# A change to a kernel

A Trainium2 kernel in raw Bass. Each change is traced through the code before it is run; then its result is given, and at the end why.

## The inputs

From the reference program:

~~~python
D_MODEL = 1024
BATCH = 1
SEQ = 1024
DEPTH = 1
PLE_DIM = 256
BLOCK = 128
EPS = 1e-6
ROPE_THETA = 10000.0
RET_HEADS = 4
RET_DK = 128
RET_DV = 128
RET_QKW = RET_HEADS * RET_DK
RET_VW = RET_HEADS * RET_DV
SGU_GROUPS = 4
SGU_GROUP_CH = 128
SGU_WIDTH = SGU_GROUPS * SGU_GROUP_CH
ATT_HEADS = 8
ATT_KV_HEADS = 2
ATT_DH = 64
ATT_GROUP = ATT_HEADS // ATT_KV_HEADS
ATT_QW = ATT_HEADS * ATT_DH
ATT_KVW = ATT_KV_HEADS * ATT_DH
WINDOW = 128
NEG_INF = -1e30
PEER_HEADS = 8
PEER_KEYS = 128
PEER_EXPERTS = PEER_KEYS * PEER_KEYS
PEER_QDIM = 256
PEER_TOPK = 16
IN_WIDTHS = (RET_QKW, RET_QKW, RET_VW, RET_VW,
             SGU_WIDTH, SGU_WIDTH,
             ATT_QW, ATT_KVW, ATT_KVW,
             D_MODEL, D_MODEL, D_MODEL)
D_IN = sum(IN_WIDTHS)
kernel_name = 'hybrid_retention_sgu_swa_peer_encoder'
_drawn_inputs = setup_inputs
def setup_inputs(seed: int = 0) -> dict:
    key = jax.random.key(seed)
    ks = jax.random.split(key, 26)
    nrm = lambda k, shp, sc: jax.random.normal(k, shp, jnp.float32) * sc
    gain = lambda k, shp: 1.0 + 0.05 * jax.random.normal(k, shp, jnp.float32)
    base_decay = jnp.log(2.0 ** (5.0 + jnp.arange(RET_HEADS, dtype=jnp.float32)) - 1.0)
    return {
        'x': nrm(ks[0], (BATCH, SEQ, D_MODEL), 1.0),
        'p': nrm(ks[1], (DEPTH, BATCH, SEQ, PLE_DIM), 1.0),
        'norm_mix': gain(ks[2], (DEPTH, D_MODEL)),
        'w_in': nrm(ks[3], (DEPTH, D_MODEL, D_IN), D_MODEL ** -0.5),
        'ret_decay': base_decay[None, None, :] + nrm(ks[4], (DEPTH, 2, RET_HEADS), 0.1),
        'ret_norm': gain(ks[5], (DEPTH, RET_VW)),
        'sgu_ln_g': gain(ks[6], (DEPTH, SGU_WIDTH)),
        'sgu_ln_b': nrm(ks[7], (DEPTH, SGU_WIDTH), 0.05),
        'sgu_w': nrm(ks[8], (DEPTH, SGU_GROUPS, BLOCK, BLOCK), BLOCK ** -0.5),
        'sgu_b': 1.0 + nrm(ks[9], (DEPTH, SGU_GROUPS, BLOCK), 0.1),
        'att_q_norm': gain(ks[10], (DEPTH, ATT_DH)),
        'att_k_norm': gain(ks[11], (DEPTH, ATT_DH)),
        'att_sink': nrm(ks[12], (DEPTH, ATT_HEADS), 0.5),
        'w_proj_ret': nrm(ks[13], (DEPTH, RET_VW, D_MODEL), RET_VW ** -0.5),
        'w_proj_sgu': nrm(ks[14], (DEPTH, SGU_WIDTH, D_MODEL), SGU_WIDTH ** -0.5),
        'w_proj_att': nrm(ks[15], (DEPTH, ATT_QW, D_MODEL), ATT_QW ** -0.5),
        'w_out': nrm(ks[16], (DEPTH, D_MODEL, D_MODEL), D_MODEL ** -0.5),
        'norm_ffn': gain(ks[17], (DEPTH, D_MODEL)),
        'peer_wq': nrm(ks[18], (DEPTH, D_MODEL, PEER_HEADS * PEER_QDIM), D_MODEL ** -0.5),
        'peer_keys': nrm(ks[19], (DEPTH, PEER_HEADS, 2, PEER_KEYS, PEER_QDIM // 2), (PEER_QDIM // 2) ** -0.5),
        'peer_u': nrm(ks[20], (DEPTH, PEER_EXPERTS, D_MODEL), D_MODEL ** -0.5),
        'peer_v': nrm(ks[21], (DEPTH, PEER_EXPERTS, D_MODEL), PEER_HEADS ** -0.5),
        'norm_ple': gain(ks[22], (DEPTH, D_MODEL)),
        'ple_gate': nrm(ks[23], (DEPTH, D_MODEL, D_MODEL), D_MODEL ** -0.5),
        'ple_proj': nrm(ks[24], (DEPTH, PLE_DIM, D_MODEL), PLE_DIM ** -0.5),
    }
def setup_inputs(seed=0):
    import zlib
    import numpy as np
    out = dict(_drawn_inputs(seed))
    spreads = {}
    factors = {'att_q_norm': 6.827, 'att_k_norm': 6.717, 'att_sink': 8.0, 'norm_ple': 6.931}
    for name, (base, spread) in spreads.items():
        noise = np.random.default_rng([zlib.crc32(name.encode()), seed]).standard_normal(out[name].shape)
        drawn = base * np.exp(spread * noise) if base else spread * noise
        out[name] = __import__('jax').numpy.asarray(drawn.astype(out[name].dtype))
    for name, factor in factors.items():
        out[name] = (out[name] * factor).astype(out[name].dtype)
    return out
~~~

## The kernel

This version passes the check below. Parts that the changes do not touch are left out, as marked.

~~~python
from contextlib import ExitStack
import numpy as np
import concourse.bass as bass
from concourse import mybir
from concourse.alu_op_type import AluOpType as ALU
F32 = mybir.dt.float32
BF16 = mybir.dt.bfloat16
U32 = mybir.dt.uint32
ACT = mybir.ActivationFunctionType
AX = mybir.AxisListType
P = 128
S, D = 1024, 1024
T = S // P
DC = D // P
assert DC == T
EPS = 1e-6
RH, RD = 4, 128
RW = RH * RD
G, GC = 4, 128
AH, AKV, AD = 8, 2, 64
AW, AKW = AH * AD, AKV * AD
WIN = 3 * P
NEG = -1e30
PH, PK, PC, TOPK = 8, 128, 128, 16
NSEL = PH * TOPK
CAND = TOPK * TOPK
PLE = 256
HB = 512
KEPT = 3
# ... lines 30 to 36 stand in the diff
    def new(self, nc, name):
        self.taken.append((name, nc.alloc_semaphore(name)))
        return self.taken[-1][1]
    def prime(self, nc):
        for name, semaphore in self.taken:
            if not name.rstrip("0123456789").endswith(("_in", "_step")):
                nc.gpsimd.sem_inc(semaphore, FIRST)
        nc.all_engine_barrier()
    def clear(self, nc):
        nc.clear_and_free_semaphores([semaphore for _, semaphore in self.taken])
        nc.all_engine_barrier()
        self.taken = []
class Order:
    def __init__(self, eng, sem):
        self.eng, self.sem, self.n = eng, sem, 0
    def __call__(self, ins):
        ins.then_inc(self.sem, 1)
        self.n += 1
        self.eng.wait_ge(self.sem, self.n)
    def hold(self):
        self.eng.sem_inc(self.sem, 1)
        self.n += 1
    def turn(self):
        self.hold()
        self.eng.sem_clear(self.sem)
        self.n = 0
def ring(eng, ins, sem, value):
    ins.then_inc(sem, 1)
    eng.wait_ge(sem, value + FIRST)
def wide(ap, n):
    return ap.unsqueeze(2).to_broadcast([ap.shape[0], ap.shape[1], n])
def over(ap, n):
    return ap.unsqueeze(1).to_broadcast([ap.shape[0], n, ap.shape[1]])
def matmuls(pe, out, pairs):
    for n, (lhsT, rhs) in enumerate(pairs):
        last = pe.matmul(out, lhsT, rhs, start=(n == 0), stop=(n == len(pairs) - 1))
# ... lines 73 to 139 left out
        pb = lambda n, s: ctx.enter_context(nc.psum_tensor("k_" + n, s, F32))
# ... lines 141 to 333 left out
def branches_stage(nc, A, R, X):
    Q_A, Q_R, G_R = (n * HB for n in range(KEPT))
    with ExitStack() as ctx:
        sem = lambda n: R["semaphores"].new(nc, "b_" + n)
        sb = lambda n, s: ctx.enter_context(nc.sbuf_tensor("b_" + n, s, F32))
        pb = lambda n: ctx.enter_context(nc.psum_tensor("b_" + n, [P, HB], F32))
# ... lines 340 to 402 left out
        def _(pe):
# ... lines 404 to 437 left out
            def tile(t, before):
# ... lines 439 to 482 left out
                for out, done, left, right in ((p5, "inner_done", st, lambda hs: v[:, hs]), (p6, "cross_b_done", qt, lambda hs: R["state_b"][:, t + 1, hs]),
                                               (p7, "cross_f_done", qt, lambda hs: R["state_f"][:, t, hs])):
                    if out is p6:
                        pe.wait_ge(Z["states_ready"], 1 + FIRST)
                    if out is p7:
# ... lines 488 to 608 left out
                to(dve.tensor_reduce(small[:, 16:20], hv(tb[:]), AX.X, ALU.add), "ss_ready")
                masked(t, (4, 5))
                masked(t, (6, 7))
                step(dve.tensor_reduce(att[:, 0:AH], sc[:], AX.X, ALU.max))
                step(tt(att[:, 0:AH], att[:, 0:AH], R["sink"][:], ALU.max))
                step(tt(att[:, 3 * AH:4 * AH], R["sink"][:], att[:, 0:AH], ALU.subtract))
                to(dve.tensor_scalar(att[:, AH:2 * AH], att[:, 0:AH], -1.0, None, ALU.mult), "max_ready")
                dve.wait_ge(Z["rms_ready"], t + 1 + FIRST)
                step(dve.reciprocal(small[:, 20:24], small[:, 20:24]))
                dve.wait_ge(Z["silu_ready"], t + 1 + FIRST)
                step(tt(hv(tb[:]), hv(silu[:]), wide(small[:, 20:24], RD), ALU.mult))
                to(tt(ta[:], ta[:], tb[:], ALU.mult), "yr_ready")
            sb_ = lambda n: hv(R["state_b"][:, n, :])
            step(dve.memset(R["state_b"][:, T, :], 0.0))
            for t in range(T - 2, -1, -1):
                step(tt(hv(ta[:]), sb_(t + 2), wide(R["decays"][:, 32 + RH:32 + 2 * RH], RD), ALU.mult))
                last = tt(sb_(t + 1), sb_(t + 1), hv(ta[:]), ALU.add)
                if t:
                    step(last)
            ring(dve, last, Z["states_ready"], 1)
            dve.wait_ge(gain_in, 16)
            tiles(dve, tile)
            keep_retained(T - 1)
            keep_probs(T - 1, range(AH))
            attended(T - 1)
GROUPS = ((0, 1), (2, 3, 4), (5, 6, 7))
PAIRS = T * NSEL // 2
HEAD_PAIRS = TOPK // 2
RING = 4
CHUNK = 2048
UNITS = 6
DIAGS = 3
TENSOR_ROWS = 2 * ((1, 3, 5, 7),) + 3 * ((1, 3, 5, 6, 7),) + 3 * ((1, 2, 3, 5, 6, 7),)
ACCS = 3
SPARE = len(GROUPS[0])
PLE_TILES = ((0, 1), (2, 3, 4, 5, 6, 7))
# ... lines 645 to 651 stand in the diff
        self.n_pa, self.n_pb, self.chunk, self.n_chunks = n_pa, n_pb, chunk, n_chunks
        self.pa, self.pb = (), ()
        self.g, self.i, self.n, self.half, self.j, self.y, self.t = g, i, n, half, j, y, t
class Plan:
    def __init__(self):
        self.jobs, self.chunks, self.last_job = [], [], {}
        self.n_y = 0
        self.of = {}
        self.group(0)
        self.group(1)
        self.ple(PLE_TILES[0])
        self.group(2)
        self.ple(PLE_TILES[1])
        self.place()
        self.count()
        self.searches()
    def add(self, key, kind, us, pa=0, pb=0, chunk=None, n_chunks=0, **at):
        job = Job(kind, us, key, pa, pb, chunk, n_chunks, **at)
        self.jobs.append(job)
        self.of[(kind, *key)] = job
        return job
    def count(self):
        self.jobs.sort(key=lambda job: job.slot)
        self.at = [[] for _ in range(self.n_slots)]
        n_pa = n_pb = 0
        for job in self.jobs:
            job.pa, n_pa = tuple(range(n_pa, n_pa + job.n_pa)), n_pa + job.n_pa
            job.pb, n_pb = tuple(range(n_pb, n_pb + job.n_pb)), n_pb + job.n_pb
            for k in range(job.n_chunks):
                self.last_job[job.chunk + k] = job
            self.at[job.slot].append(job)
        self.tails, self.heads = ([[] for _ in range(self.n_slots)] for _ in range(2))
        for job in self.jobs:
            if job.head is not None and job.head < job.slot:
                self.tails[job.slot].append(job)
# ... lines 687 to 689 left out
    def take(self, source, *indices):
        first = len(self.chunks)
        self.chunks += [(source, n) for n in indices]
        return first
    def group(self, g):
        tiles = GROUPS[g]
        k = len(tiles)
        for kind, first in (("vs", 0), ("us", 2)):
            c = self.take("w_late", first, first + 1)
# ... lines 699 to 715 left out
        for half in range(2):
# ... lines 717 to 762 left out
    def place(self):
        slot, used = 0, 0.0
        jobs = iter([job for job in self.jobs if job.t is None])
        for job in jobs:
# ... lines 767 to 774 left out
        for key, after in OPENING:
            self.of[key].slot = slot + after
        self.first = slot + 6
        rest = [job for job in jobs if job.slot is None]
        us, at = 0.0, float(self.first)
        of_group = [sum(job.us for job in rest if job.g == g) for g in range(len(GROUPS))]
        rate = [PROLOGUE_US] + [0.0] * (len(GROUPS) - 1)
        begin = self.first + of_group[0] / PROLOGUE_US
        for g in range(1, len(GROUPS)):
            end = self.first + GROUPS[g][0] * NSEL // 2 - 2 * HEAD_PAIRS - 8
            rate[g] = of_group[g] / (end - begin)
            begin = self.first + len(PLE_TILES[0]) * NSEL // 2 + 8
        for job in rest:
            if job.g == 2:
                at = max(at, float(begin))
            at = max(at, float(self.earliest(job)))
            if job.n_chunks == 2:
                job.head = int(at)
                at += job.us / 2 / rate[job.g]
                job.slot = int(at)
                at += job.us / 2 / rate[job.g]
            else:
                job.slot = int(at)
                at += job.us / rate[job.g]
        self.end = self.first + PAIRS
        self.n_slots = self.end + 12
        self.place_ple()
    def ple(self, tiles):
        c = self.take("w_late", 34, 35, 36, 37)
        for t in tiles:
            self.add((t,), "hturn", 1.8, pb=2, t=t)
            for half in range(2):
                self.add((t, half), "pproj", 1.8, pb=1, t=t, half=half)
            for half in range(2):
                self.add((t, half), "pgate", 6.9, pa=1, chunk=c + 2 * half, n_chunks=2, t=t, half=half)
    def place_ple(self):
        free = 0
        for t in range(T):
            queries = [job.slot for job in self.jobs if job.kind == "query" and job.g <= (t not in PLE_TILES[0]) + 1]
# ... lines 814 to 820 stand in the diff
    def searches(self):
        self.order = [(t, h) for t in range(T) for h in range(PH)]
        self.parts, self.part_slot = [[] for _ in range(self.n_slots)], {}
        ready = lambda q: self.of["scored", self.order[q][0], self.order[q][1] // 2].slot + 1
        def put(slot, q, part):
            assert slot >= ready(q), (slot, q, ready(q))
            self.parts[slot].append((q, part))
            self.part_slot[q, part] = slot
        for q in range(2):
            for part, after in enumerate((-2, -2, -2, -1)):
                put(self.first + after + q, q, part)
        for q in range(2, T * PH):
            for part, after in enumerate((3, 4, 5, 7)):
                put(self.first + (q - 2) * HEAD_PAIRS + after, q, part)
def late_stage(nc, A, R, X):
    plan = Plan()
    with ExitStack() as ctx:
        sem = lambda n: R["semaphores"].new(nc, "l_" + n)
        sb = lambda n, s, d=F32: ctx.enter_context(nc.sbuf_tensor("l_" + n, s, d))
        psum = lambda n, s: ctx.enter_context(nc.psum_tensor("l_" + n, s, F32))
        K, K0 = max(len(g) for g in GROUPS), len(GROUPS[0])
        rows = sb("rows", [P, SLOTS, 2 * D])
        ring_rest = sb("ring", [P, RING - 2, CHUNK])
        xt = R["xt"]
        yt = sb("yt", [P, 2 * K * RW])
        merged = sb("merged", [P, K, D])
        ht, o = sb("ht", [P, D]), sb("o", [P, D])
        xn, acc = sb("xn", [P, 2, D]), sb("acc", [P, ACCS, D])
        sgk = sb("sgk", [P, 2 * PH * PK])
        gain = sb("gain", [P, D])
        p_t = sb("p_t", [P, 2, 2, P])
        diag = [sb(f"diag{n}", [P, P]) for n in range(DIAGS)]
        s_in = sb("s_in", [P, 2, 2, PK])
        hot = sb("hot", [P, TOPK, 2, TOPK])
        top, top_at, top_f = sb("top", [P, 2, TOPK]), sb("top_at", [P, 2, TOPK], U32), sb("top_f", [P, 2, TOPK])
        best, best_at = sb("best", [P, 2, TOPK]), sb("best_at", [P, TOPK], U32)
# ... lines 857 to 865 left out
        pb = [psum(f"pb{n}", [P, HB]) for n in range(4)]
# ... lines 867 to 880 left out
        wide_chunk = lambda first, c: chunk(first + c // 4).rearrange("p (c n) -> p c n", c=4)[:, c % 4, :]
# ... lines 882 to 885 left out
        turned = lambda g, i: (ht, o, gain)[i][:] if GROUPS[g] is last else xt[:, i, :]
# ... lines 887 to 900 left out
        row_in = [sem(f"row{n}_in") for n in range(SLOTS)]
# ... lines 902 to 919 left out
        def freed_pb(eng, n):
            eng.wait_ge(pb_free[n % 4], n // 4 + 1)
        def loaded(eng, n):
            wait(eng, ring_in[n % RING], (n // RING + (n % RING >= 2)) * 16)
        def pair_of(s):
            g = s - plan.first
            return g if 0 <= g < PAIRS else None
        @block.sync
        def _(sp):
# ... lines 929 to 954 left out
            def load_mixing(g):
                if g == 1:
                    sp.wait_ge(pb_done, plan.of["score", 0, 4 * len(GROUPS[0]) - 1].pb[0] + 1)
                if g == 2:
                    sp.wait_ge(pb_done, plan.of["pproj", PLE_TILES[0][-1], 1].pb[0] + 1)
# ... lines 960 to 978 left out
            def load_xn(t):
# ... lines 980 to 982 left out
                wait(sp, dot_done, (t - 1) * NSEL)
# ... lines 984 to 994 left out
            def load_p(t):
                if t > 1:
                    sp.wait_ge(pb_done, plan.of["pproj", t - 2, 1].pb[0] + 1)
# ... lines 998 to 1003 left out
                load_chunk(n)
            load_mixing(0)
            sp.dma_start(b_mix[:], A["sgu_b_col"]).then_inc(b_mix_in, 16)
            load_group(0)
            sp.dma_start(gain[:], A["norm_ffn"].partition_broadcast(P)).then_inc(gain_in, 16)
            chunks_at, scores_at, normed_at = ([[] for _ in range(plan.n_slots)] for _ in range(3))
            for g, group in enumerate(GROUPS):
                for i in range(len(group) if 0 < g < len(GROUPS) - 1 else 0):
                    normed_at[plan.of["out", g, 1, i].slot + 3].append((g, i))
            for n in range(RING, len(plan.chunks)):
                chunks_at[plan.last_job[n - RING].slot].append(n)
            for q, (t, h) in list(enumerate(plan.order))[2:]:
                scores_at[max(plan.part_slot[q - 2, 2] if q > 1 else 0, plan.of["scored", t, h // 2].slot)].append(q)
            for s in range(plan.n_slots):
                for g in range(len(GROUPS)):
                    if s == plan.of["proj", g, 1, len(GROUPS[g]) - 1].slot:
                        load_branch(g, 2)
                    if s == plan.of["turn", g, len(GROUPS[g]) - 1].slot:
                        load_x(g)
                        load_keys(g)
                    if g and s == plan.of["score", g - 1, 4 * len(GROUPS[g - 1]) - 1].slot:
                        load_group(g)
                    if g and s == (plan.of["score", 0, 4 * len(GROUPS[0]) - 1] if g == 1 else plan.of["pproj", PLE_TILES[0][-1], 1]).slot + 1:
                        load_mixing(g)
                for g, i in normed_at[s]:
                    store_normed(g, i)
                for q in scores_at[s]:
                    load_scores(q)
                for t in range(K0, last[0]):
                    g = [n for n, group in enumerate(GROUPS) if t in group][0]
                    stored = plan.of["out", g, 1, GROUPS[g].index(t)].slot + 5
                    if s == max(stored, plan.first - 1 if t < 2 else plan.first + (t - 1) * NSEL // 2 + 1):
                        load_xn(t)
                    given = plan.of["pgate", t - ACCS, 1].slot + 4 if t >= ACCS else 0
                    if s == max(stored, plan.first - 1 if t < 2 else plan.first + (t - 1) * NSEL // 2 + 9, given):
                        load_h(t)
# ... lines 1040 to 1046 stand in the diff
                            store_half(t, half)
                for n in range(len(PLE_TILES)):
                    if s == plan.of["score", n + 1, 4 * len(GROUPS[n + 1]) - 1].slot + 1:
                        load_wp(n)
            for n in range(ACCS):
                sp.wait_ge(out_done[n], len(range(n, T, ACCS)) * 32)
        @block.gpsimd
        def _(pool):
            def row(r):
                c, n = divmod(r, TOPK)
                if n == 0:
                    pool.wait_ge(chosen, c + 1)
                    pool.tensor_copy(at[:, c % 2, :], expert[:, c % 3, :]).then_inc(at_ready, 1)
                    pool.wait_ge(at_ready, c + 1)
                if r >= SLOTS:
                    if on_tensor(r - SLOTS):
                        pool.wait_ge(acc2_done, n_pe(r - SLOTS) + 1)
                    else:
                        pool.wait_ge(acc_done, n_dve(r - SLOTS) + 1)
                pool.indirect_dma_start(out=rows[:, r % SLOTS, :], out_offset=None, in_=A["peer_uv"],
                                        in_offset=bass.IndirectOffsetOnAxis(ap=at[:, c % 2, n:n + 1], axis=0)).then_inc(row_in[r % SLOTS], 16)
            for r in range(T * NSEL):
                row(r)
            for k in range(SLOTS):
                pool.wait_ge(row_in[k], len(range(k, T * NSEL, SLOTS)) * 16)
        @block.tensor
        def _(pe):
            def into_pa(n):
                wait(pe, pa_free[n % 2], n // 2)
                return pa[n % 2]
            def into_pb(n):
                wait(pe, pb_free[n % 4], n // 4)
                return pb[n % 4]
            def turn8(job, x_c):
                for half in range(2):
                    out = into_pb(job.pb[half])
# ... lines 1083 to 1120 left out
            def proj(job):
# ... lines 1122 to 1124 left out
                if br == 1:
                    freed_pb(pe, plan.of["yst", job.g, job.i].pb[0])
# ... lines 1127 to 1132 left out
            def out(job, whole):
                for n in plan.of["turn", job.g, job.i].pb:
                    freed_pb(pe, n)
                last = head(job, into_pb(job.pb[0])[:], mt(job.i), whole)
                if whole:
                    last.then_inc(pb_done, 1)
            def out_rest(job):
                tail(job, pb[job.pb[0] % 4][:], mt(job.i)).then_inc(pb_done, 1)
            def turn_normed(job):
                pe.wait_ge(xs_ready, sum(len(group) for group in GROUPS[:job.g]) + job.i + 1)
                turn8(job, lambda c: scaled(job.g, job.i)[:, c * P:(c + 1) * P])
            def query(job, whole):
                for n in plan.of["xt", job.g, job.i].pb:
                    freed_pb(pe, n)
                last = head(job, into_pa(job.pa[0])[:], turned(job.g, job.i), whole)
                if whole:
                    last.then_inc(pa_done, 1)
            def query_rest(job):
                tail(job, pa[job.pa[0] % 2][:], turned(job.g, job.i)).then_inc(pa_done, 1)
            def turn_query(job):
                freed_pa(pe, query_of[job.y].pa[0])
                o = into_pb(job.pb[0])
                for c in range(4):
                    last = pe.transpose(o[:, c * P:(c + 1) * P], q_of(job.y)[:, c * P:(c + 1) * P], R["ident"][:])
                last.then_inc(pb_done, 1)
            def score(job):
                pe.wait_ge(keys_in, 16 * (job.g + 1))
                freed_pb(pe, qturn_of[job.y].pb[0])
                o = into_pb(job.pb[0])
                for c in range(4):
                    last = pe.matmul(o[:, c * P:(c + 1) * P], qt_of(job.y)[:, c * P:(c + 1) * P], keys[:, job.j * 4 + c, :], start=True, stop=True)
                last.then_inc(pb_done, 1)
            def turn_sum(job):
                pe.wait_ge(h2_ready, job.t + 1)
                turn8(job, lambda c: sum_of(job.t)[:, c * P:(c + 1) * P])
            def project(job):
                n = [n for n, tiles in enumerate(PLE_TILES) if job.t in tiles][0]
                pe.wait_ge(wp_in, (n + 1) * 16)
                pe.wait_ge(pt_in[job.t % 2], (job.t // 2 + 1) * 16)
# ... lines 1172 to 1181 stand in the diff
                pe.wait_ge(diag_ready, n_pe(r) + 1)
                if first:
                    wait(pe, h2_ready, r // NSEL)
                for half in range(2):
                    hs = slice(half * HB, (half + 1) * HB)
                    ins = pe.matmul(acc2[:, hs], diag[n_pe(r) % DIAGS][:], rows[:, r % SLOTS, D + half * HB:D + (half + 1) * HB], start=first, stop=last)
                ins.then_inc(acc2_done, 1)
            query_of = {job.y: job for job in plan.jobs if job.kind == "query"}
            qturn_of = {job.y: job for job in plan.jobs if job.kind == "qturn"}
            rests = {"vs": gate_rest, "us": gate_rest, "gate": gate_rest, "out": out_rest, "query": query_rest, "pgate": gate_product_rest}
            programs = {"vs": gate, "us": gate, "mix": mix, "yst": turn_gated, "gate": gate, "proj": proj, "turn": turn, "out": out, "xt": turn_normed, "query": query, "qturn": turn_query, "score": score,
                        "hturn": turn_sum, "pproj": project, "pgate": gate_product}
            for s in range(plan.n_slots):
                g = pair_of(s - 1)
                if g is not None:
                    for r in (2 * g, 2 * g + 1):
                        if on_tensor(r):
                            weigh(r)
                for job in plan.tails[s]:
                    rests[job.kind](job)
                for job, partly in plan.heads[s]:
                    if job.n_chunks == 2:
                        programs[job.kind](job, not partly)
                    else:
                        programs[job.kind](job)
        @block.scalar
        def _(act):
            order = Order(act, act_step)
            def gelu_gated(job):
                act.wait_ge(pa_done, job.pa[0] + 1)
                wait(act, h_out[job.i], (nth(job.g, job.i) - 1 - (job.i < K0)) * 16)
                act.activation(vg(job.i) if job.kind == "vs" else ug(job.i), pa[job.pa[0] % 2][:], ACT.Gelu).then_inc(pa_free[job.pa[0] % 2], 1)
            def deviation(g, i):
                act.wait_ge(var_ready, number(g, i) + 1)
                act.activation(mv[:, i, 2:3], mv[:, i, 1:2], ACT.Sqrt, scale=1.0, bias=R["eps"][:]).then_inc(std_ready, 1)
# ... lines 1217 to 1224 left out
            def sigmoid_gate(job):
# ... lines 1226 to 1228 left out
                if job.g == 2 and job.n == 0:
                    act.wait_ge(pb_done, plan.of["pproj", PLE_TILES[0][-1], 1].pb[0] + 1)
                if job.n:
                    freed_pb(act, plan.of["proj", job.g, job.n - 1, job.i].pb[0])
# ... lines 1233 to 1238 left out
            def norm(g, i):
                k = sum(len(group) for group in GROUPS[:g]) + i
                freed_pb(act, plan.of["out", g, 1, i].pb[0])
# ... lines 1242 to 1248 left out
            def keep_normed(job):
                g, i = job.g, job.i
                if GROUPS[g] is not last:
# ... lines 1252 to 1268 left out
            def keep_scores(job):
# ... lines 1270 to 1276 left out
                freed_pb(act, n)
# ... lines 1278 to 1301 left out
                act.activation(o[:, job.half * HB:(job.half + 1) * HB], pa[n % 2][:], ACT.Sigmoid, scale=prms[:, 2:3]).then_inc(pa_free[n % 2], 1)
            def convert(q):
                act.wait_ge(parts_ready, q + 1)
                act.copy(part_f[:], part_u[:])
                act.mul(top_f[:, 0, :], top_at[:, 0, :], float(PK))
                act.copy(top_f[:, 1, :], top_at[:, 1, :]).then_inc(converted, 1)
            def exponentials(q):
                act.wait_ge(best_ready, q + 1)
                act.mul(total[:, q % 2, 0:1], best[:, q % 2, 0:1], -1.0).then_inc(neg_ready, 1)
                act.wait_ge(neg_ready, q + 1)
                act.activation(soft[:, q % 2, :], best[:, q % 2, :], ACT.Exp, bias=total[:, q % 2, 0:1], scale=1.0, accum_out=total[:, q % 2, 1:2]).then_inc(exp_ready, 1)
                act.wait_ge(exp_ready, q + 1)
            def share(q):
                act.wait_ge(sum_ready, q + 1)
                act.mul(gates[:, q % 3, :], soft[:, q % 2, :], total[:, q % 2, 2:3]).then_inc(gate_ready, 1)
                act.wait_ge(gate_ready, q + 1)
            def weights(g):
                c, k = divmod(g, HEAD_PAIRS)
                n = 2 * k
                act.wait_ge(dot_done, 2 * g + 2)
                act.activation(dots[:, n:n + 2], dots[:, n:n + 2], ACT.Gelu).then_inc(act_done, 1)
                act.wait_ge(act_done, g + 1)
                for r in (2 * g, 2 * g + 1) if on_tensor(2 * g) else (2 * g + 1, 2 * g):
                    m = r % TOPK
                    ins = act.mul(wts[:, m:m + 1], dots[:, m:m + 1], gates[:, c % 3, m:m + 1])
                    if on_tensor(r):
                        order(ins)
                        wait(act, acc2_done, n_pe(r) - DIAGS + 1)
                        act.mul(diag[n_pe(r) % DIAGS][:], R["ident"][:], wts[:, m:m + 1]).then_inc(diag_ready, 1)
                    else:
                        ins.then_inc(wts_ready, 1)
            qturn_of = {job.y: job for job in plan.jobs if job.kind == "qturn"}
            programs = {"vs": gelu_gated, "us": gelu_gated, "yst": keep_gated, "gate": sigmoid_gate, "turn": keep_merged, "xt": keep_normed, "query": keep_query, "qturn": keep_turned, "score": keep_scores,
                        "hturn": keep_sum, "pgate": sigmoid_sum}
            norms_at, deviations_at = ([[] for _ in range(plan.n_slots)] for _ in range(2))
            for g, group in enumerate(GROUPS):
                for i in range(len(group)):
                    deviations_at[plan.of["vs", g, i].slot + 2].append((g, i))
                    norms_at[plan.of["out", g, 1, i].slot + (2 if g else 2 + i)].append((g, i))
# ... lines 1341 to 1346 stand in the diff
                for g, i in deviations_at[s]:
                    deviation(g, i)
                for g, i in norms_at[s]:
                    norm(g, i)
                for q, part in plan.parts[s - 1] if s else ():
                    if part == 2:
                        convert(q)
# ... lines 1354 to 1361 stand in the diff
        def _(dve):
            order = Order(dve, dve_step)
            tt = dve.tensor_tensor
            grid = lambda ap: ap.rearrange("p (a b) -> p a b", a=TOPK)
            square, hots = [P, TOPK, TOPK], [P, TOPK, 2, TOPK]
            def evacuate(n, ins):
                ins.then_inc(pb_free[n % 4], 1)
                freed_pb(dve, n)
            def variance(job):
                i = job.i
                freed_pa(dve, job.pa[0])
                dve.bn_stats(bn[:], vg(i)).then_inc(bn_step, 1)
                dve.wait_ge(bn_step, number(job.g, i) + 1)
                dve.bn_aggr(mv[:, i, 0:2], bn[:]).then_inc(var_ready, 1)
                dve.wait_ge(var_ready, number(job.g, i) + 1)
            def normalise(g, i):
                k = number(g, i)
                dve.wait_ge(std_ready, k + 1)
                order(dve.reciprocal(mv[:, i, 3:4], mv[:, i, 2:3]))
                order(dve.tensor_scalar(vg(i), vg(i), mv[:, i, 0:1], mv[:, i, 3:4], ALU.subtract, ALU.mult))
                dve.wait_ge(ln_in, (g + 1) * 32)
                order(tt(vg(i), vg(i), ln_g, ALU.mult))
                tt(vg(i), vg(i), ln_b, ALU.add).then_inc(vn_ready, 1)
                dve.wait_ge(vn_ready, k + 1)
            def gated(job):
                n, i = job.pb[0], job.i
                by_group = lambda ap: ap.rearrange("p (g n) -> p g n", g=G)
                dve.wait_ge(pb_done, n + 1)
                dve.wait_ge(b_mix_in, 16)
                evacuate(n, tt(by_group(vg(i)), by_group(pb[n % 4][:]), wide(b_mix[:], GC), ALU.add))
                freed_pa(dve, plan.of["us", job.g, i].pa[0])
                tt(ug(i), ug(i), vg(i), ALU.mult).then_inc(ys_ready, 1)
                dve.wait_ge(ys_ready, number(job.g, i) + 1)
            def merge(job):
                br, half = divmod(job.n, 2)
                m = merged[:, job.i, half * HB:(half + 1) * HB]
# ... lines 1398 to 1430 left out
            def output(t, half):
                hs, n = slice(half * HB, (half + 1) * HB), plan.of["pproj", t, half].pb[0]
# ... lines 1433 to 1444 left out
            def search_keys(q, half):
                if q < 2:
                    freed_pb(dve, plan.of["score", 0, 0].pb[0])
# ... lines 1448 to 1463 left out
                order(tt(hot[:], part_f[:].rearrange("p k a -> p a k").unsqueeze(3).to_broadcast(hots),
                         R["iota16"][:].unsqueeze(1).unsqueeze(1).to_broadcast(hots), ALU.is_equal))
                order(tt(hot[:], hot[:], top_f[:].unsqueeze(1).to_broadcast(hots), ALU.mult))
                ins = dve.tensor_reduce(expert[:, q % 3, :], hot[:].rearrange("p a k b -> p a (k b)"), AX.X, ALU.add)
                ins.then_inc(chosen, 1)
                dve.wait_ge(chosen, q + 1)
                dve.wait_ge(exp_ready, q + 1)
                dve.reciprocal(total[:, q % 2, 2:3], total[:, q % 2, 1:2]).then_inc(sum_ready, 1)
                dve.wait_ge(sum_ready, q + 1)
            def dot(r):
                t, n = r // NSEL, r % TOPK
                if r % NSEL == 0 and K0 <= t < last[0]:
                    dve.wait_ge(xn_in[t % 2], t // 2 * 16)
                dve.wait_ge(row_in[r % SLOTS], (r // SLOTS + 1) * 16)
                u = rows[:, r % SLOTS, 0:D]
                dve.scalar_tensor_tensor(out=u, in0=u, scalar=1.0, in1=xn_of(t), op0=ALU.mult, op1=ALU.mult,
                                         accum_out=dots[:, n:n + 1]).then_inc(dot_done, 1)
            def weigh(r):
                t, n = r // NSEL, r % TOPK
                dve.wait_ge(wts_ready, n_dve(r) + 1)
                wait(dve, acc_done, n_dve(r))
                if r % NSEL == 0 and K0 <= t < last[0]:
                    dve.wait_ge(acc_in[t % ACCS], (t // ACCS + (t % ACCS >= K0)) * 16)
                dve.scalar_tensor_tensor(out=sum_of(t), in0=rows[:, r % SLOTS, D:2 * D], scalar=wts[:, n:n + 1], in1=sum_of(t),
                                         op0=ALU.mult, op1=ALU.add).then_inc(acc_done, 1)
            def finish(t):
                dve.wait_ge(acc_done, n_dve((t + 1) * NSEL))
                dve.wait_ge(acc2_done, n_pe((t + 1) * NSEL))
                tt(sum_of(t), sum_of(t), acc2[:], ALU.add).then_inc(h2_ready, 1)
                dve.wait_ge(h2_ready, t + 1)
            programs = {"vs": variance, "mix": gated, "proj": merge, "out": add_input, "hturn": reciprocal_rms}
            scales_at, normed_at = ([[] for _ in range(plan.n_slots)] for _ in range(2))
            for g, group in enumerate(GROUPS):
                for i in range(len(group)):
                    normed_at[plan.of["vs", g, i].slot + 3].append((g, i))
                    scales_at[plan.of["out", g, 1, i].slot + (3 if g else 2 + 2 * i)].append((g, i))
            for s in range(plan.n_slots):
                order.turn()
                for g, i in scales_at[s]:
                    scale(g, i)
                for g, i in normed_at[s]:
                    normalise(g, i)
                for job in plan.at[s - 1] if s else ():
                    if job.kind in programs:
                        programs[job.kind](job)
                if pair_of(s) is not None:
                    dot(2 * pair_of(s))
                    dot(2 * pair_of(s) + 1)
                g = pair_of(s - 1)
                if g is not None:
                    for r in (2 * g, 2 * g + 1):
                        if not on_tensor(r):
                            weigh(r)
                if g is not None and (2 * g + 2) % NSEL == 0:
                    finish(2 * g // NSEL)
                for t in range(T):
                    for half in range(2):
                        if s == plan.of["pgate", t, half].slot + 2:
                            output(t, half)
                for q, part in plan.parts[s]:
                    if part < 2:
                        search_keys(q, part)
                    else:
                        (search_pairs, choose)[part - 2](q)
SPILLS = {"xnt": [T, P, DC * P], "v": [T, P, RW], "kt": [T, P, RW], "yt": [T, P, 2 * RW], "h": [T, P, D], "xn": [T, P, D],
          "s": [T, P, 2 * PH * PK]}
def build_program(nc, A, X=None):
    if X is None:
        X = {n: nc.dram_tensor(f"kept_{n}", s, F32).ap() for n, s in SPILLS.items()}
    with ExitStack() as ctx:
        R = {"semaphores": Semaphores()}
        for n, s, d in (("ident", [P, P], F32), ("eps", [P, 1], F32), ("col_ple", [P, DC], F32), ("iota16", [P, TOPK], F32)):
            R[n] = ctx.enter_context(nc.sbuf_tensor("all_" + n, s, d))
        R["ring"] = ctx.enter_context(nc.sbuf_tensor("all_ring", [P, 2, CHUNK], F32))
        R["xt"] = ctx.enter_context(nc.sbuf_tensor("all_xt", [P, max(len(group) for group in GROUPS), D], F32))
        with ExitStack() as mixers:
            for n, s in (("col_mix", [P, DC]), ("col_ret", [P, RH]), ("sink", [P, AH]), ("decays", [P, 40]), ("decay_mask", [P, RH, P]), ("state_f", [P, T + 1, RW]), ("state_b", [P, T + 1, RW]), ("ka_t", [P, T + 2, P]), ("va", [P, T + 2, AKW]),
                         ("w_branches", [P, DC, KEPT * HB])):
                R[n] = mixers.enter_context(nc.sbuf_tensor("mix_" + n, s, F32))
            keys_stage(nc, A, R, X)
            R["semaphores"].clear(nc)
            branches_stage(nc, A, R, X)
            R["semaphores"].clear(nc)
        late_stage(nc, A, R, X)
def constants():
    def rotary(dim):
# ... lines 1550 to 1572 left out
    w = np.asarray(w_in[0])
    offs = np.cumsum([0, RW, RW, RW, RW, G * GC, G * GC, AW, AKW, AKW, D, D, D])
    q_r, k_r, v_r, g_r, u_s, v_s, q_a, k_a, v_a, g0, g1, g2 = (w[:, offs[n]:offs[n + 1]] for n in range(12))
    heads = [n // 2 + (AH // AKV) * (n % 2) for n in range(AH)]
    by_head = [slice(n * AD, (n + 1) * AD) for n in heads]
    q_a = np.concatenate([q_a[:, s] for s in by_head], axis=1)
    wpa = np.concatenate([np.asarray(w_proj_att[0])[s] for s in by_head], axis=0)
    def quarters(w):
        w = np.asarray(w).reshape(-1, 4, P, HB).transpose(0, 2, 1, 3)
        return [part.reshape(P, CHUNK) for part in w]
    late = quarters(v_s) + quarters(u_s)
    for n in range(UNITS):
        br, half = divmod(n, 2)
        cols = slice(half * HB, (half + 1) * HB)
        late += quarters((g0, g1, g2)[br][:, cols])
        late += quarters((np.asarray(w_proj_ret[0]), np.asarray(w_proj_sgu[0]), wpa)[br][:, cols])
    for w_square in (np.asarray(w_out[0]), np.asarray(peer_wq[0]), np.asarray(ple_gate[0])):
        for column in range(0, w_square.shape[1], HB):
            late += quarters(w_square[:, column:column + HB])
    arrays = {
        "x": c(np.asarray(x[0]).reshape(T, P, D)),
        "p_t": c(np.asarray(p[0, 0]).reshape(T, P, 2, P).transpose(0, 3, 2, 1)),
        "w_keys": chunks(np.concatenate([k_r, v_r, k_a, v_a], axis=1)),
        "w_branches_kept": c(np.concatenate([q_a, q_r, g_r], axis=1).reshape(DC, P, KEPT * HB)),
        "w_late": np.stack(late),
        "ple_proj": chunks(ple_proj[0]),
        "peer_keys_t": c(np.asarray(peer_keys[0]).reshape(2 * PH, PK, PC).transpose(2, 0, 1)),
        "peer_uv": np.concatenate([peer_u[0], peer_v[0]], axis=1),
        "norm_mix_col": col(norm_mix[0]), "ret_norm_col": col(ret_norm[0]), "norm_ple_col": col(norm_ple[0]), "norm_ffn": np.asarray(norm_ffn[0]),
        "ret_decay": np.asarray(ret_decay[0]).reshape(2 * RH), "att_sink": np.asarray(att_sink[0])[heads],
        "att_q_norm": np.asarray(att_q_norm[0]), "att_k_norm": np.asarray(att_k_norm[0]),
        "sgu_ln_g": np.asarray(sgu_ln_g[0]), "sgu_ln_b": np.asarray(sgu_ln_b[0]),
        "sgu_w_t": c(np.asarray(sgu_w[0]).transpose(2, 0, 1)), "sgu_b_col": c(np.asarray(sgu_b[0]).T),
    }
    return {n: c(a) for n, a in (arrays | constants()).items()}
def kernel(**inputs):
# ... lines 1609 to 1615 stand in the diff
    r = run_bass_kernel_spmd(nc, [{f"in_{n}": a for n, a in arrays.items()}], core_ids=[0])
    return r.results[0]["out"].reshape(1, S, D)
~~~

## The check

Each version is built for the chip and then run in the instruction-level simulator with its race detector on. The run must end, and the outputs must be finite and agree with the reference within bounds. A version can fail by a data race, a semaphore race, a deadlock, NaN or inf, wrong values, a read of memory that it has not written, or a refusal by the build. The simulator fills memory that was never written with NaN and refuses most reads of bytes that still belong to an earlier tile. The race detector takes semaphore waits and drains, with what follows from them, as order. Queue order serves between TensorE's matmuls and transposes, except in the row-tile case below; on another engine it does not order a compute instruction's write after an earlier compute instruction's read, whatever the distance. It also counts as data races, when nothing orders them, two engines on one PSUM bank and 32-partition quadrant, reads included; two matmuls from different row tiles of one tiling mode into one bank and quadrant; and two Pool instructions in which different Q7 cores both read or both write the same 16 partitions, the cores being counted from each operand's start partition. A wait on an engine's compute instruction covers its earlier compute instructions. Most reads of SBUF or PSUM bytes last written under another tensor's name are refused, padding included.

## Change 1, to the kernel above

~~~diff
--- before.py
+++ after.py
@@ -30,7 +30,8 @@
 NR = 4 * (RD // 2)
 NA = 2 * (AD // 2)
 FIRST = 1
-SLOTS = 11
+SLOTS = 12
+SCRATCH = 8192
 class Semaphores:
     def __init__(self):
         self.taken = []
@@ -645,7 +646,7 @@
 PROLOGUE_US = 6.5
 OPENING = ((("xt", 0, 0), 0), (("query", 0, 0), 1), (("xt", 0, 1), 1), (("qturn", 0, 0), 2), (("score", 0, 0), 3), (("query", 0, 1), 4), (("query", 0, 2), 5))
 def on_tensor(r):
-    return r % 8 in TENSOR_ROWS[r // NSEL]
+    return r % 8 in TENSOR_ROWS[r // NSEL] and r != T * NSEL - 1
 class Job:
     def __init__(self, kind, us, at, n_pa, n_pb, chunk, n_chunks, g=None, i=None, n=None, half=None, j=None, y=None, t=None):
         self.kind, self.us, self.at, self.slot, self.head = kind, us, at, None, None
@@ -814,7 +815,7 @@
             slot = max(self.first + (t + 1) * NSEL // 2, max(queries) + 12, free)
             self.of["hturn", t].slot = slot + 1
             for half in range(2):
-                self.of["pproj", t, half].slot = slot + 2
+                self.of["pproj", t, half].slot = slot + 2 if t < T - 1 else slot - 3
                 self.of["pgate", t, half].head = slot + 3 + 2 * half
                 self.of["pgate", t, half].slot = slot + 4 + 2 * half
             free = slot + 8
@@ -1040,7 +1041,7 @@
                 for n in chunks_at[s]:
                     load_chunk(n)
                 for t in range(T):
-                    if s == plan.of["hturn", t].slot - 3:
+                    if s == plan.of["pproj", t, 0].slot - 4:
                         load_p(t)
                     for half in range(2):
                         if s == plan.of["pgate", t, half].slot + 2:
@@ -1172,10 +1173,10 @@
                 hs = slice(job.half * HB, (job.half + 1) * HB)
                 matmuls(pe, into_pb(job.pb[0])[:], [(p_t[:, job.t % 2, k, :], wp[:, k, hs]) for k in range(2)]).then_inc(pb_done, 1)
             def gate_product(job, whole):
-                for n in plan.of["hturn", job.t].pb:
-                    freed_pb(pe, n)
+                freed_pb(pe, plan.of["hturn", job.t].pb[0])
                 head(job, into_pa(job.pa[0])[:], ht, whole)
             def gate_product_rest(job):
+                freed_pb(pe, plan.of["hturn", job.t].pb[1])
                 tail(job, pa[job.pa[0] % 2][:], ht).then_inc(pa_done, 1)
             def weigh(r):
                 first, last = n_pe(r) == n_pe(r // NSEL * NSEL), n_pe(r) + 1 == n_pe((r // NSEL + 1) * NSEL)
@@ -1341,6 +1342,8 @@
             for s in range(plan.n_slots):
                 if s % 8 == 0:
                     order.turn()
+                if pair_of(s) is not None:
+                    weights(pair_of(s))
                 for job in plan.at[s - 1] if s else ():
                     if job.kind in programs:
                         programs[job.kind](job)
@@ -1354,8 +1357,6 @@
                         exponentials(q)
                     if part == 3:
                         share(q)
-                if pair_of(s) is not None:
-                    weights(pair_of(s))
             for i in range(K):
                 act.wait_ge(h_out[i], (nth(len(GROUPS) - 2, i) - (i < K0)) * 16)
         @block.vector
@@ -1609,7 +1610,7 @@
     import concourse.bacc as bacc
     from concourse.bass_utils import run_bass_kernel_spmd
     arrays = layout(**inputs)
-    nc = bacc.Bacc("TRN2", target_bir_lowering=False, num_devices=1)
+    nc = bacc.Bacc("TRN2", target_bir_lowering=False, num_devices=1, dynamic_dma_scratch_size=SCRATCH)
     A = {n: nc.dram_tensor(f"in_{n}", a.shape, mybir.dt.from_np(a.dtype), kind="ExternalInput").ap() for n, a in arrays.items()}
     A["out"] = nc.dram_tensor("out", (T, P, D), F32, kind="ExternalOutput").ap()
     build_program(nc, A)
~~~

### Trace

1. The diff, hunk by hunk.
 - `SLOTS` 11 to 12, `SCRATCH = 8192`: touches `rows`, `row_in` and every `r % SLOTS`.
 - `on_tensor` excludes r = 1023: touches `n_pe`, `n_dve`, `acc2_done`, `wts_ready`, `diag_ready`.
 - `pproj` of t = 7 moves from slot+2 to slot-3: touches pb numbering.
 - `load_p` is keyed on pproj slot-4: touches `p_t`, `pt_in`.
 - `gate_product` splits the waits on the two hturn pb banks between head and tail.
 - The Scalar loop moves `weights(pair_of(s))` to the front of each slot, ahead of jobs, deviations, norms and parts: touches `dots`, `gates`, `wts`, `diag`, `dot_done`.
 - Bacc receives `dynamic_dma_scratch_size=SCRATCH`.

2. Rows. One slot is 2*1024*4 = 8192 bytes per partition, so `rows` grows from 90112 to 98304. The Trainium skill's SBUF page counts a 16 KiB descriptor scratch out of 224 KiB; a scratch of 8192 bytes gives back 8192. The growth and the saving are equal, so a kernel that fitted still fits. The `rows` indices in `row`, `dot` and the Tensor engine's `weigh` use `% SLOTS`, and `row_in` has SLOTS semaphores. Each gather is one row per partition. Whether half the scratch holds its descriptors in flight is not settled by the printed lines.

3. `on_tensor(1023)`: 1023 % 8 = 7, which was in the last tuple (1, 2, 3, 5, 6, 7). It now goes to the Vector engine. In `weights`, r = 1022 has 1022 % 8 = 6, on tensor, so the order is (1022, 1023); 1023 ends in `wts_ready`, and the Vector loop runs `weigh(1023)` from the same predicate. The Tensor engine's `last` follows `n_pe`, whose definition is left out; if it counts `on_tensor`, row 1022 becomes the last one and stop falls there.

4. pproj for t = 7. `hturn` is at slot+1 and pproj at slot-3, so `count` sorts pproj first and its pb number comes before hturn's. `load_p(7)` fires at pproj slot-4 and waits for pproj of t = 5. Is the tile loaded in time? `project` waits `pt_in[1]` at (7//2+1)*16 = 64, the fourth load into buffer 1, which closes arrival. The holding of the two banks until `output` depends partly on omitted Vector lines.

5. `gate_product` head waits pb[0] of hturn, the tail waits pb[1]. Head and tail bodies are left out. In the printed `turn8`, each half goes to its own bank, and an x slice of four chunks belongs to each; a head working on the first chunk pair would need only half 0. No finding rests here.

6. Scalar loop, first trip. For q = 0, `for part, after in enumerate((-2, -2, -2, -1))` puts parts 0 to 2 at first-2 and part 3 at first-1. Scalar runs `plan.parts[s - 1]`, so `convert(0)` and `exponentials(0)` run at s = first-1 and `share(0)` at s = first. `pair_of(first)` is 0, so `weights(0)` is also at s = first. Which comes first now? The new block precedes the parts loop, so `weights(0)` is issued ahead of `share(0)`.

7. Does a wait bring `share(0)` forward? `weights(0)` waits `dot_done` 2 and `act_done` 1. Both dots come from the Vector loop's slot first. They need rows 0 and 1, which need `chosen` 1 from `choose(0)` at Vector slot first-1, and that needs `exp_ready` 1 from Scalar slot first-1. Nothing in that chain needs `share(0)`. There is no wait on `gate_ready` in `weights`.

8. What is read? c = 0, k = 0; `on_tensor(0)` is false, so the order is r = 1, then r = 0: `act.mul(wts[:, 1:2], dots[:, 1:2], gates[:, 0, 1:2])`. The printed writer of `gates` is `share`, with q % 3. Index 0 is first written by `share(0)`, which stands later in the same Scalar queue. Queues run in issue order, so on every schedule this scale operand is read before its first write. The bytes are either never written, or last written by a tensor of an earlier stage.

9. Could slot first stall earlier? The opening places ("query", 0, 2) at slot+5 = first-1; query is not in the Vector programs. On the Vector engine, `choose(1)` (part 3 of q = 1 at slot first) waits `exp_ready` 2, whose `exponentials(1)` is at Scalar slot first, now behind `weights(0)`; but the dots come before `choose(1)` in that Vector slot. No printed line closes a cycle at this slot; the omitted part of `place` and the body of `scale` are not visible.

10. Middle trips of `gates`. For q = 1 part 3 is at first+0, `share(1)` at first+1, first use at g = 8. For q = 2 part 3 is at first+7, `share(2)` at first+8, first use at g = 16. Later heads keep a lead of 8 slots. Only head 0 loses its write-before-read.

11. A second ordering fault follows for r = 0: its multiply only does `then_inc(wts_ready, 1)`, and `share(0)`, waiting on `sum_ready` 1, overwrites `gates[:, 0, :]` with no Scalar wait on that read. That is a possible write-after-read race, later than the read itself.

12. Jobs moved behind `weights`. A group 1 "vs" job in slot v lies in the pair range, because `rest` starts at `self.first`. At s = v+1 the Vector engine runs `variance`, with `freed_pa(dve, job.pa[0])`, before `dot(...)`. The matching `then_inc(pa_free...)` is in `gelu_gated` at Scalar s = v+1, now behind `weights`, which waits for the dots of slot v+1. `variance` waits gelu, gelu stands behind `weights`, and `weights` waits for dots that stand behind `variance`. The definition of `freed_pa` on this engine is left out, but by its `freed_pb` sibling it waits for the free count. This cycle is a deadlock, reached many slots after pair 0.

13. Weighing. The read of `gates[:, 0, :]` at slot first is met first and is certain. The reversed `gates` read and write come next as a possible race, then the hang at the first group 1 "vs" slot. If unwritten bytes only yielded NaN and the run went on, the hang or a NaN could be the reported result instead. The forecast is a refused or uninitialised read of `gates`, with a deadlock as the nearest alternative.

Verdict before the run: it reads memory that it has not written, or goes out of bounds (chance of passing: 3 in 100).

### Result

The version read memory that it had not written, or went out of bounds.

~~~text
RuntimeError: Attempt to read data for sbuf tensor l_gates (id: 100) accessed memory that's uninitialized
~~~

## Trying a fix

Step 8 found it: `l_gates` is the tensor `gates`, read by the hoisted `weights(0)` before `share(0)`. Id 100 is only its identifier. A repair must put jobs and shares before `weights`; the first also removes step 12's likely hang, while conversions and exponentials can stay behind.

~~~diff
--- before.py
+++ after.py
@@ -1343,6 +1343,4 @@
                 if s % 8 == 0:
                     order.turn()
-                if pair_of(s) is not None:
-                    weights(pair_of(s))
                 for job in plan.at[s - 1] if s else ():
                     if job.kind in programs:
@@ -1353,9 +1351,12 @@
                     norm(g, i)
                 for q, part in plan.parts[s - 1] if s else ():
+                    if part == 3:
+                        share(q)
+                if pair_of(s) is not None:
+                    weights(pair_of(s))
+                for q, part in plan.parts[s - 1] if s else ():
                     if part == 2:
                         convert(q)
                         exponentials(q)
-                    if part == 3:
-                        share(q)
             for i in range(K):
                 act.wait_ge(h_out[i], (nth(len(GROUPS) - 2, i) - (i < K0)) * 16)
~~~

`share(0)` now fills `gates[:, 0, :]` before `weights(0)`, and each job releases its bank before the dots are awaited. `convert(1)` and `exponentials(1)` follow `weights(0)`, but both dots precede `choose(1)` on Vector, so no cycle closes. The remaining risk lies in parts the first fault hid: the left-out `n_pe` for row 1023, the split `ht` wait, the early last `pproj` and the 8192-byte scratch. A pass is likelier than not. Chance of passing: 77 in 100.

The patched version passed the check.

The run confirms that the order closes the `gates` read; no chip run was made. The patch cures the fault, but `weights` leads only conversions and exponentials, so most of the hoist is given up. "must put jobs and shares before `weights`" is too strong: of the shares only `share(0)` has to move, and Vector's dots ahead of `variance` would also break step 12's likely cycle, which rests on the left-out `freed_pa`.

## Why change 1 failed

The deciding rule is in the code: a value must be written before it is read, and here one queue issues the read ahead of its first write. Before the change, `weights` followed `share(q)` in the slot, and the `wait_ge(gate_ready, q + 1)` of `share` completed the write. The Trainium skill's PSUM page calls the ScalarE queue strict FIFO, so a chip too would multiply by stale bytes and corrupt the first two weights of head 0, `wts[:, 0:2]`, for every token of tile 0 (not run).

The trace in hindsight. The forecast was right. Step 8 decided it, on the slot arithmetic of step 6. Step 7 has one false link: of `chosen` 1 it says "that needs `exp_ready` 1". In `choose`, `ins.then_inc(chosen, 1)` stands before `dve.wait_ge(exp_ready, q + 1)`; the dots still need `exp_ready` 1, through Vector queue order, so the conclusion holds.

Step 11's write-after-read race (not run) is absent from the patched version, where `share(0)` precedes `weights(0)`. Step 12's hang is likely and not run; it rests on the left-out `freed_pa`. The patched version runs the Scalar jobs of a slot before `weights`, which breaks that cycle. Step 2 left open whether the halved scratch is enough, and steps 3, 4 and 5 leaned on left-out lines (`n_pe`, `output`, `head` and `tail`); the patched version keeps those edits, and its pass supports them in the simulator only.

To carry over. When a consumer moves to the front of a software-pipelined slot, compare its first trip with the slot of the first producer. Then check whether the other engine issues what the consumer waits for before anything that waits on work now behind the consumer.
